# A change to a kernel

A Trainium2 kernel in Tile. Each change is traced through the code before it is run; then its result is given, and at the end why.

## The inputs

From the reference program:

~~~python
D_MODEL = 1024
BATCH = 1
SEQ = 1024
DEPTH = 1
MEM_LEN = 256
MIX_W = 512
N_BRANCH = 3
S5_GROUP_CH = 16
S5_GROUPS = MIX_W // S5_GROUP_CH
S5_STATE = 64
GLA_HEADS = 4
GLA_DK = 64
GLA_DV = 128
GLA_GATE_RANK = 16
GLA_TAU = 16.0
GLA_CHUNK = 64
ATT_GROUPS = ((128, 1), (512, 4), (2048, 16))
ATT_HEADS_PER_GROUP = 4
N_ATT_HEADS = ATT_HEADS_PER_GROUP * len(ATT_GROUPS)
ATT_HEAD_DIM = MIX_W // ATT_HEADS_PER_GROUP
ATT_BLOCK = 128
ALIBI_MAX_EXP = 8.0
X_HEADS = 4
X_HEAD_DIM = D_MODEL // X_HEADS
D_FF = 4 * D_MODEL
RMS_EPS = 1e-6
PROJ_WIDTHS = (MIX_W,
               GLA_HEADS * GLA_DK,
               GLA_HEADS * GLA_DK,
               GLA_HEADS * GLA_DV,
               GLA_GATE_RANK,
               GLA_HEADS * GLA_DV,
               N_ATT_HEADS * ATT_HEAD_DIM,
               N_ATT_HEADS * ATT_HEAD_DIM,
               N_ATT_HEADS * ATT_HEAD_DIM,
               N_BRANCH * D_MODEL)
D_IN = sum(PROJ_WIDTHS)
~~~

The reference program's inputs, by name, type and shape:

~~~text
x: float32 [1, 1024, 1024]
mem: float32 [1, 256, 1024]
g_mix: float32 [1, 1024]
w_in: float32 [1, 1024, 9744]
s5_a_re: float32 [1, 32, 64]
s5_a_im: float32 [1, 32, 64]
s5_log_step: float32 [1, 32]
s5_b_re: float32 [1, 32, 64, 16]
s5_b_im: float32 [1, 32, 64, 16]
s5_c_re: float32 [1, 32, 16, 64]
s5_c_im: float32 [1, 32, 16, 64]
s5_d: float32 [1, 512]
w_glu: float32 [1, 512, 512]
b_glu: float32 [1, 512]
w_gla_gate: float32 [1, 16, 256]
b_gla_gate: float32 [1, 256]
g_gla_out: float32 [1, 128]
w_branch: float32 [1, 3, 512, 1024]
w_out: float32 [1, 1024, 1024]
g_mem: float32 [1024]
g_cross: float32 [1, 1024]
w_xq: float32 [1, 1024, 1024]
w_xkv: float32 [1, 1024, 2048]
w_xo: float32 [1, 1024, 1024]
g_mlp: float32 [1, 1024]
w_up: float32 [1, 1024, 4096]
w_down: float32 [1, 4096, 1024]
g_final: float32 [1024]
~~~

## The kernel

This version passes the check below. Parts that the changes do not touch are left out, as marked.

~~~python
import math
from contextlib import ExitStack
import numpy as np
import concourse.bass as bass
import concourse.tile as tile
from concourse import mybir
F32 = mybir.dt.float32
F32R = mybir.dt.float32r
U8 = mybir.dt.uint8
AF = mybir.ActivationFunctionType
ALU = mybir.AluOpType
AX = mybir.AxisListType
PSUM = bass.MemoryType.PSUM
DRAM = bass.MemoryType.DRAM
P = 128
D = 1024
SEQ = 1024
NT = SEQ // P
KD = D // P
FF = 4096
MEM = 256
EPS = 1e-6
# ... lines 23 to 26 left out
NCH = SEQ // L5
# ... lines 28 to 30 left out
NI = 6
# ... lines 32 to 34 left out
OUT = (NT, P, KD, P)
NWAIT = 2
NSUB = 2
S5_SAVED = {"GTr": [4, 128], "GTi": [4, 128], "CLr": [576], "CLi": [576], "Tz": [8, 128], "ctab": [516], "stab": [516]}
# ... lines 39 to 45 stand in the diff
GLA_LV = (0, 2, 4, 6)
GLA_OUT = (0, 2, 4, 5, 7, 9)
GLA_O1 = 4
GLA_PER = 16
GATES_EARLY = [(1, j) for j in range(4)] + [(0, j) for j in range(4)] + [(2, 0)]
MARKS = []
class Sides:
    def __init__(self):
        self.live = []
    def add(self, gen, rate):
        s = [gen, rate, 0.0]
        self.live.append(s)
        return s
    def tick(self, w=1.0):
        for s in list(self.live):
            s[2] += s[1] * w
            while s[2] >= 1.0 and s in self.live:
                s[2] -= 1.0
                self._step(s)
    def _step(self, s):
        try:
            next(s[0])
        except StopIteration:
            self.live.remove(s)
    def finish(self, s):
        while s in self.live:
            self._step(s)
def body(tc, I, out, dbg=None, stop=None):
    nc = tc.nc
    PE, V, S, G, SP = nc.tensor, nc.vector, nc.scalar, nc.gpsimd, nc.sync
    es = ExitStack()
    uid = [0]
    def T(pool, shape, tag, dt=F32, bufs=None):
        uid[0] += 1
        return pool.tile(shape, dt, tag=tag, name=f"{tag}_{uid[0]}", bufs=bufs)
    def tap(name, ap):
        if dbg is not None and name in dbg:
# ... lines 83 to 89 left out
    cst = es.enter_context(pool("cst"))
    wp = es.enter_context(pool("wp"))
    slot = es.enter_context(pool("slot"))
    ev = es.enter_context(pool("ev"))
# ... lines 94 to 99 left out
    def qtile(shape):
        return T(pq, shape, "q")
    def tt(eng, o, a, b, op):
        return eng.tensor_tensor(out=o, in0=a, in1=b, op=op)
    def mul(o, a, b, eng=None):
        return tt(eng or V, o, a, b, ALU.mult)
    def add(o, a, b, eng=None):
        return tt(eng or V, o, a, b, ALU.add)
    def sub(o, a, b, eng=None):
        return tt(eng or V, o, a, b, ALU.subtract)
    def ts(o, a, s1, op0, s2=None, op1=None, eng=None):
        kw = {} if op1 is None else dict(op1=op1)
        return (eng or V).tensor_scalar(out=o, in0=a, scalar1=s1, scalar2=s2, op0=op0, **kw)
    def stt(o, a, s, b, op0, op1):
        return V.scalar_tensor_tensor(out=o, in0=a, scalar=s, in1=b, op0=op0, op1=op1)
    def act(o, a, f, **kw):
        return S.activation(o, a, f, **kw)
    def f(ap):
        return ap.bitcast(F32)
    def split(hi, lo, src, eng=None):
        S.copy(hi, src)
        sub(lo, src, f(hi), eng=eng)
    last = [""]
    def mark(nm):
        if dbg is not None:
            MARKS.append((nm, last[0]))
    def mm(o, l, r, start=True, stop=True):
        i = PE.matmul(o, l, r, start=start, stop=stop)
        last[0] = i.ins.name if hasattr(i, 'ins') else getattr(i, 'name', '')
    npool, close_n = open_pool("n0", side="right")
    xs = []
    def p0_x(t, q):
        x = T(npool, [P, KD, P], "x", bufs=4)
        q.dma_start(x, I["x"][t])
        xs.append(x)
    p0_x(0, SP)
    gv = T(cst, [P, 5, KD], "gv")
    G.dma_start(gv, I["c_g"])
# ... lines 138 to 146 stand in the diff
    V.memset(hsum, 0.0)
    V.memset(hsum[0:64, 0:1], 1.0)
    V.memset(hsum[64:128, 1:2], 1.0)
    def tr(o, a):
        n = a.shape[0]
        PE.transpose(o, a, ident[:n, :n])
    A_hi = T(slot, [P, KD * SEQ], "A_hi", F32R)
    A_lo = T(slot, [P, KD * SEQ], "A_lo", F32R)
    H = [a.rearrange("p (k n) -> p k n", k=KD) for a in (A_hi, A_lo)]
    H2 = [a.rearrange("p (h k n) -> p h k n", h=2, k=KD) for a in (A_hi, A_lo)]
    sides = Sides()
    state = {}
    blocks = []
    def plan(src):
        blocks.append(src if isinstance(src, list) else [src])
# ... lines 162 to 164 left out
    def win(c0, n=256):
        plan(kp(w_in[:, c0:c0 + n]))
# ... lines 167 to 190 left out
    for nm, nb in (("w_out", 4), ("w_xkv", 8), ("w_xq", 4), ("w_xo", 4)):
# ... lines 192 to 199 left out
    HB = 1056
    class Stream:
# ... lines 202 to 227 left out
        def begin(self, i):
# ... lines 229 to 232 left out
            hi = T(wp, [P, 2 * HB], "whi", F32R, bufs=2)
            lo = T(wp, [P, 2 * HB], "wlo", F32R, bufs=2)
# ... lines 235 to 238 left out
        def tick(self, eng=None):
            if self.todo:
                hi, lo, q, n = self.todo.pop(0)
                a = (q % 2) * n
                split(hi, lo, self.raw[0][:, a:a + n], eng)
                if q % 2:
                    self.raw.pop(0)
                    self.load()
        def next(self, ahead=True):
            i = self.i
            self.i += 1
            while self.todo:
                self.tick()
            if ahead:
                self.begin(i + 1)
            hi, lo, k, c = self.hl.pop(i)
            return [x[:, :k * c].rearrange("p (k c) -> p k c", k=k) for x in (hi, lo)]
    ws = Stream()
# ... lines 257 to 259 left out
    def defer(fn, n=1):
# ... lines 261 to 264 left out
    def spend(ns):
        clock[0] += ns
        while clock[0] >= TICK:
            clock[0] -= TICK
            clock[1] += 1
            while late and late[0][0] <= clock[1]:
                late.pop(0)[1]()
            if clock[1] % 2 == 0:
                ws.tick()
            sides.tick()
    def gemm(ps, lhs, rhs, K):
        for k in range(K):
# ... lines 277 to 279 left out
            for d in rh.shape[1:]:
                n *= d
            ns = max(107.0, n / 2.4)
            mm(ps, lh, rh, start=(k == 0), stop=False)
            mm(ps, lh, rl, start=False, stop=False)
            mm(ps, ll, rh, start=False, stop=(k == K - 1))
            if k < K - 1:
                spend(3 * ns)
        clock[0] += 3 * ns
    def both(fn):
        return lambda k: (fn(0, k), fn(1, k))
# ... lines 291 to 348 stand in the diff
    YB_d = [T(dr, [P, 4, SEQ], f"YB_d{x}", F32R) for x in range(2)]
    M1_d = T(dr, [KD, P, SEQ], "M1_d")
    s5_d = {n: [T(dr, [P] + w, f"{n}_d{q}") for q in range(4)] for n, w in S5_SAVED.items()}
    LR = T(gin, [P, NT, 16], "LR")
    def r_evac(j, t, ps):
# ... lines 354 to 364 stand in the diff
            o = (d0 + a) % P
            mul(rg[:, a:b], rg[:, a:b], gob[:, o:o + b - a], eng=G)
            a = b
        SP.dma_start(RG_d[:, t, d0:d0 + n], rg)
    rho = T(cst, [P, 16], "rho")
    def s5a(p, prm):
# ... lines 371 to 373 left out
        are, aim, lst, dD, i32, Br, Bi, Cr, Ci = prm
        yield
        D0 = T(p, [32, N, 16], "D0")
        mul(D0, dD.unsqueeze(2).to_broadcast([32, N, 16]), i32.unsqueeze(1).to_broadcast([32, N, 16]))
# ... lines 378 to 384 left out
        act(rho, er, AF.Exp, scale=8.0)
# ... lines 386 to 452 left out
        r2c, r2s, rc, rs = t_(), t_(), t_(), t_()
        V.tensor_copy(rc, cs)
        V.tensor_copy(rs, sn)
        for _ in range(3):
# ... lines 457 to 550 left out
    def late_loads():
# ... lines 552 to 558 left out
        SP.dma_start(s5prm[1], I["s5_a_im"])
        yield
        for x in range(2):
            SP.dma_start(s5prm[2][x * 64:(x + 1) * 64, :], I["s5_log_step"][x].partition_broadcast(64))
        yield
        SP.dma_start(s5prm[3], I["s5_d"])
        SP.dma_start(s5prm[4], I["c_id16"])
        yield
        for i, nm in enumerate(("s5_b_re", "s5_b_im", "s5_c_re", "s5_c_im")):
            SP.dma_start(s5prm[5 + i], I[nm])
# ... lines 569 to 571 left out
    for i in range(N_WARM):
        mm(wps[:, :P], ones, ones)
    def p1_gemm(t, j, i):
        w = w01[j]
        ps = mtile([P, 264])
        def lhs(k):
            for fn, x in plan1.get((i, k), []):
                fn(x)
# ... lines 580 to 597 stand in the diff
    next(lload)
    gemms = []
    for t in range(NT):
        gemms += [(t, j) for j in range(2 if t < NI else 1)]
    plan1 = {}
# ... lines 603 to 618 stand in the diff
        p1_gemm(t, j, i)
        if j == 0:
            next(lload, None)
    ws.begin(2)
    for _ in lload:
        pass
    V.tensor_copy(lmask, lm32)
    close_n()
    s5ap, close_s5a = open_pool("s5a", side="right")
    sd_s5a = sides.add(s5a(s5ap, s5prm), RATE["s5prep"])
    for t in range(NI, NT):
        for _ in range(4 // (NT - NI)):
            ws.tick()
        p1_gemm(t, 1, None)
    tap("hT_hi", f(A_hi))
    def fm(w, evac, rhs, nf=2, nh=2, K=KD, width=512, mid=None):
        for h in range(nh):
            for fi in range(nf):
                if h == 1 and fi == 0 and mid is not None:
                    mid()
                ps = mtile([P, width])
                gemm(ps, both(lambda x, k: w[x][:, k, fi * P:(fi + 1) * P]), both(lambda x, k: rhs(x, k, h)), K)
                evac(fi, h, ps)
    def fmH(w, evac):
        fm(w, evac, lambda x, k, h: H[x][:, k, h * 512:(h + 1) * 512])
    def tm(w, evac, lhs, n=256, K=KD, nt=NT, pre=None):
        for t in range(nt):
            if pre is not None:
                pre(t)
# ... lines 648 to 660 stand in the diff
            if qd > 3:
                return
            for n in names:
                two = n in ("Ut", "ctab", "stab")
                t = got[qd][n] = T(p, [P, 8, P] if n == "Ut" else [P] + S5_SAVED[n], n, bufs=2 if two else 1)
# ... lines 666 to 669 left out
        for _ in range(2):
            yield
        for qd in range(4):
            cur = got[qd]
# ... lines 674 to 676 left out
            for q in range(2):
                ps = qtile([P, 4, P])
# ... lines 679 to 681 left out
                cp(Ug[:, 4 * q:4 * q + 4, :], ps)
            yield
            SS = []
            for l in ("GTr", "GTi"):
                o = qtile([P, 4, P])
                for j in range(4):
                    for x in range(2):
                        mm(o[x * 64:(x + 1) * 64, j, :], cur[l][:, j, x * 64:(x + 1) * 64], Ug[:, 2 * j + x, :])
                SS.append(o)
                yield
            Sr, Si = SS
# ... lines 693 to 699 stand in the diff
            yield
            add(Vr, Vr, va, eng=G)
            mul(Vi, Si, c1)
            sub(Vi, Vi, vb)
            yield
            load(qd + 1, ("GTr", "GTi"))
            for v in (Vr, Vi):
                for j in range(4):
                    V.tensor_tensor_scan(out=v[:, j, :], data0=rho[:, j0 + j:j0 + j + 1].to_broadcast([P, NCH]),
                                         data1=v[:, j, :], initial=0.0, op0=ALU.mult, op1=ALU.add)
                yield
            load(qd + 1, ("ctab", "stab"))
            Xr, Xi = T(p, [P, 4, NCH], "Xr"), T(p, [P, 4, NCH], "Xi")
            m = NCH - 1
            c_, s_ = ctab[:, :, 1:NCH], stab[:, :, 1:NCH]
            G.memset(Xr[:, :, 0], 0.0)
            G.memset(Xi[:, :, 0], 0.0)
            mul(va[:, :, :m], Vi[:, :, :m], s_, eng=G)
            mul(vb[:, :, :m], Vi[:, :, :m], c_, eng=G)
# ... lines 719 to 740 left out
            for q in range(2):
# ... lines 742 to 744 left out
                hi, lo = (g_.rearrange("p (c t) -> p t c", t=L5)[:, 4 * q:4 * q + 4, :] for g_ in gh)
# ... lines 746 to 790 left out
    def gla(p, B, GQ, GK, GV):
# ... lines 792 to 795 left out
        def tpair(tp, base):
# ... lines 797 to 799 left out
            def at(tick, fn):
                ev_list.append((base + tick, len(ev_list), fn))
# ... lines 802 to 809 left out
            def e1():
                mul(s["Qe"], s["Qe"], q_)
                act(s["Ke"], s["Ke"], AF.Exp, scale=1.0 / 16)
            def e2():
# ... lines 814 to 816 left out
            def e3():
                s["dg"] = dg = qtile([P, 4, 2])
# ... lines 819 to 833 left out
            def level(li, Hh, l0):
                nb = 256 // (2 * Hh)
# ... lines 836 to 871 left out
            def outp(t, o0):
# ... lines 873 to 875 left out
                def oa():
# ... lines 877 to 882 left out
                    for hp in range(2):
                        for x in range(2):
                            h = 2 * hp + x
                            mm(pu[x * 64:(x + 1) * 64, hp, :], s["KeT"][:, t * 2 + hp, x * 64:(x + 1) * 64], GV[:, tg, h * P:(h + 1) * P])
                def ob():
                    rg = r["rg"] = T(p, [P, 512], "rg")
                    SP.dma_start(rg, RG_d[:, tg, :])
                    for hp in range(2):
                        for x in range(2):
                            o = slice(x * 64, (x + 1) * 64)
                            stt(St2[o, hp, x, :], St[o, hp, x, :], eEnd[o, hp, tg:tg + 1], r["pu"][o, hp, :], ALU.mult, ALU.add)
                    st = r["st"] = T(ev, [P, 8], "gst", bufs=2)
                    jk = T(ev, [P, 512], "e1", bufs=2)
                    for h in range(4):
                        act(jk[:, h * P:(h + 1) * P], r["po"][:, h, :], AF.Square, accum_out=st[:, h:h + 1])
                    rstd(st[:, 4:8], st[:, 0:4], P, 4)
                def oc():
                    o1 = r["o1"] = T(ev, [P, 4, P], "e2", bufs=2)
                    mul(o1, r["po"], r["st"][:, 4:8].unsqueeze(2).to_broadcast([P, 4, P]))
                def od():
                    o2 = r["o1"].rearrange("p h d -> p (h d)")
                    mul(o2, o2, r["rg"], eng=G)
                def oe():
                    pt = r["pt"] = qtile([P, 4, P])
# ... lines 907 to 914 stand in the diff
                for i, fn in enumerate((oa, ob, oc, od, oe, of)):
                    at(o0 + GLA_OUT[i], fn)
            o0 = GLA_L0 + GLA_SP * 6 + GLA_LV[3] + 1
            outp(0, o0)
# ... lines 919 to 923 left out
        for tick, _, fn in ev_list:
            while now < tick:
                now += 1
                yield
            fn()
# ... lines 929 to 952 stand in the diff
        fmH(ws.next(), gate_evac(n, j))
    mark("s5a_fin")
    sides.finish(sd_s5a)
    close_s5a()
    mark("v")
# ... lines 958 to 964 stand in the diff
        mark("gla_fin")
        close_gt()
        close_gin()
        ghp, state["close_gh"] = open_pool("gh")
        GH = state["GH"] = [T(ghp, [P, 4, SEQ], f"GH{x}", F32R) for x in range(2)]
        bgl = state["bgl"] = T(ghp, [P, 4], "bgl")
        s5p, close_s5 = open_pool("s5b")
        sd_p2[1] = RATE["s5b"]
        yield from s5b(s5p, GH)
# ... lines 974 to 976 left out
    sd_p2 = sides.add(p2(), 1.0)
    mark("gates")
    for n, j in GATES_EARLY[GV_AT:]:
        fmH(ws.next(), gate_evac(n, j))
    sides.finish(sd_p2)
    GH, bgl = (state[x] for x in ("GH", "bgl"))
    ypool, close_y = open_pool("yy")
    mark("glu")
    tap("GH_hi", f(GH[0]))
    YA = [T(ypool, [P, 4, SEQ], f"YA{x}", F32R) for x in range(2)]
    def glu_evac(fi, h, ps):
        sl = slice(h * 512, (h + 1) * 512)
        sg = T(ev, [P, 512], "e1", bufs=2)
        act(sg, ps, AF.Sigmoid, bias=bgl[:, fi:fi + 1])
        y = T(ev, [P, 512], "e2", bufs=2)
        add(y, f(GH[0][:, fi, sl]), f(GH[1][:, fi, sl]))
        mul(y, y, sg)
        defer(lambda: split(YA[0][:, fi, sl], YA[1][:, fi, sl], y))
    fm(ws.next(), glu_evac, lambda x, k, h: GH[x][:, k, h * 512:(h + 1) * 512], nf=4, K=4)
    tap("YA_hi", f(YA[0]))
    def yb_load():
        for k in range(4):
            for x in range(2):
                G.dma_start(GH[x][:, k, :], YB_d[x][:, k, :])
                yield
# ... lines 1002 to 1008 stand in the diff
        pre = {}
        def fetch(i):
            if i >= len(seq):
                return
            fi, h = seq[i]
# ... lines 1014 to 1020 stand in the diff
                m = src(fi, h)
            pre[i] = (lg, m)
        look = LOOK if src is None else 2
        w = ws.next()
        for i in range(look - 1):
            fetch(i)
        for i, (fi, h) in enumerate(seq):
            fetch(i + look - 1)
            lg, m = pre.pop(i)
            if sig is None:
                act(lg, lg, AF.Sigmoid)
            else:
                lg = sig(fi, h)
            ps = mtile([P, 512])
            gemm(ps, both(lambda x, k: w[x][:, k, fi * P:(fi + 1) * P]),
# ... lines 1036 to 1042 stand in the diff
            o = T(ev, [P, 512], "e2", bufs=2)
            mul(o, ps, lg)
            add(o, o, state["m0", fi, h], eng=G)
            SP.dma_start(M1_d[4 * j + fi, :, h * 512:(h + 1) * 512], o)
        return dst
    for j in range(2):
        branch(0, j, YA, None, dst0)
        if j == 0:
            sides.finish(sd_yb)
        branch(1, j, GH, None, dst1(j))
    close_y()
    state["close_gh"]()
    mark("att")
    o0pool, close_o0 = open_pool("o0", side="right")
    opool, close_o = open_pool("o12", side="right")
    apool, close_a = open_pool("att")
# ... lines 1059 to 1064 left out
    def att(ip, g, h, q, k, v, O, st):
# ... lines 1066 to 1073 left out
        def stA(h, b):
# ... lines 1075 to 1087 left out
            pr = T(apool, [P, 256], "pr", bufs=3)[:, :n]
            act(pr, nl, AF.Exp, scale=-1.0, bias=st[:, h, 0, b:b + 1], accum_out=st[:, h, 1, b:b + 1])
            res[h, b] = (pr, kc[0] // P, n // P)
        def stB(h, b):
            pr, kb, n = res[h, b]
# ... lines 1093 to 1122 left out
    def merge(ip, O):
        Lt = []
        for _ in range(MW):
# ... lines 1126 to 1139 left out
        for _ in range(MW):
# ... lines 1141 to 1166 left out
        for _ in range(MW):
# ... lines 1168 to 1178 left out
        for _ in range(MW):
# ... lines 1180 to 1197 left out
    QS = -(float(P) ** -0.5)
    def att_side(ip, g, h, q, k, v, O, Os, st):
        yield from att(ip, g, h, q, k, v, O, st)
# ... lines 1201 to 1205 left out
    for ip in range(2):
        Os_prev, Os = Os, []
        for g in range(3):
            d = DIL[g]
            st = T(apool, [P, 2, 2, 8], "st", bufs=2)
            def qk_block(h):
                bw = 256 if g < 2 else 128
                bias = T(apool, [P, bw], "bias", bufs=2)
                SP.dma_start(bias, I["c_bias"][g, 2 * ip + h, :, 0:bw])
# ... lines 1215 to 1230 stand in the diff
                if g == 0:
                    return H[x][:, kk, b * P:(b + 1) * P]
                if g == 1:
                    r, bb = b // 2, b % 2
                    return H[x][:, kk, bb * 512 + r:(bb + 1) * 512:4]
                return H[x][:, kk, b::8]
            qk = qk_block(0)
            if prev is not None:
                sides.finish(prev)
# ... lines 1240 to 1246 stand in the diff
            Os.append(O)
            if g == 0:
                O0s.append(O)
            prev = sides.add(att_side(ip, g, 0, qk[:, 0, :], qk[:, 1, :], v, O, None, st), RATE["att"])
            qk = qk_block(1)
            sides.finish(prev)
            prev = sides.add(att_side(ip, g, 1, qk[:, 0, :], qk[:, 1, :], v, O, list(Os), st), RATE["att"])
    mark("gates2")
    prev[1] = 1.2
    def load_x(X):
        for t in range(NT):
            S.dma_start(X[:, t], I["x"][t])
            yield
    def p4():
        while prev in sides.live:
            yield
        close_a()
        xp, state["close_x"] = open_pool("xp")
        state["X"] = X = T(xp, [P, NT, KD, P], "X")
        state["sd_x"] = sides.add(load_x(X), RATE["loadx"])
        yield from merge(1, Os)
# ... lines 1268 to 1270 left out
        YC = state["YC"] = [T(yp, [P, 4, SEQ], f"YC{x}", F32R) for x in range(2)]
# ... lines 1272 to 1284 left out
    YC, X, close_y, close_x = (state[x] for x in ("YC", "X", "close_y", "close_x"))
    tap("YC_hi", f(YC[0]))
    def m_src(j):
        def src(fi, h):
            m = T(ev, [P, 512], f"e{1 + fi % 2}", bufs=2)
            SP.dma_start(m, M1_d[4 * j + fi, :, h * 512:(h + 1) * 512])
            return m
        return src
    def dst2(j):
        def dst(fi, h, ps, lg, m):
            mul(lg, ps, lg)
            add(m, lg, m, eng=G)
            defer(lambda: split(H2[0][:, h, 4 * j + fi, :], H2[1][:, h, 4 * j + fi, :], m), DEF2)
        return dst
    for j in range(2):
        branch(2, j, YC, m_src(j), dst2(j))
    sides.finish(sd_mg)
    sides.finish(state["sd_x"])
    flush()
    tap("MG_hi", f(A_hi))
    close_y()
    mark("w_out")
    kvpool, close_kv = open_pool("kv")
    KT = [T(kvpool, [P, 4, MEM], f"kv{x}") for x in range(2)]
# ... lines 1309 to 1344 stand in the diff
                for fi in range(2):
                    if j == 0 and ready is not None:
# ... lines 1347 to 1399 stand in the diff
    OX = []
    SC = 1.0 / 16
    cross = {"done": 0}
    def cross_attention():
        units = [(p, h) for p in range(4) for h in range(4)]
# ... lines 1405 to 1410 stand in the diff
            t, c = n % 2, slice(n // 2 * 512, n // 2 * 512 + 512)
            split(*(x[:, t, c] for x in VS), VM[t][:, c])
        def qsplit(u):
            if u >= len(units):
                return
            p, h = units[u]
            t = T(kvpool, [P, 2, 2, MEM], f"kv{u % 3}", F32R)
            hi, lo = t[:, 0], t[:, 1]
            q = QX[p // 2][:, 2 * h:2 * h + 2, p % 2 * 256:(p % 2 + 1) * 256]
            (G if QS_POOL else S).tensor_copy(hi, q) if QS_POOL else S.copy(hi, q)
            sub(lo, q, f(hi), eng=G)
            qs[u] = (hi, lo)
        def cA(u):
            p, h = units[u]
            qh, ql = qs.pop(u)
            ps = qtile([P, 2, MEM])
            for t in range(2):
                for i in range(2):
                    a = slice(t * P, (t + 1) * P)
                    kh, kl = (x[:, 2 * h + i, :] for x in KS)
                    mm(ps[:, t, :], qh[:, i, a], kh, start=(i == 0), stop=False)
                    mm(ps[:, t, :], qh[:, i, a], kl, start=False, stop=False)
                    mm(ps[:, t, :], ql[:, i, a], kh, start=False, stop=(i == 1))
            sc[u] = ps
        def cS(u):
            ps = sc[u]
            st = T(ev, [P, 4, 2], "cst", bufs=4)
            V.tensor_reduce(out=st[:, 0, :], in_=ps, op=ALU.max, axis=AX.X)
            ts(st[:, 1, :], st[:, 0, :], -SC, ALU.mult)
# ... lines 1440 to 1446 stand in the diff
        def cS2(u):
            pr, st = pr_[u]
            V.reciprocal(st[:, 3, :], st[:, 2, :])
            for t in range(2):
                if PR_ACT:
                    act(pr[:, t, :], pr[:, t, :], AF.Copy, scale=st[:, 3, t:t + 1])
                else:
                    ts(pr[:, t, :], pr[:, t, :], st[:, 3, t:t + 1], ALU.mult)
        def cB(u):
            pr, _ = pr_.pop(u)
            ps = qtile([P, 2, 256])
            for i in range(2):
                for t in range(2):
                    tr(ps[:, i, t * P:(t + 1) * P], pr[:, t, i * P:(i + 1) * P])
            pt_[u] = [T(ev, [P, 2, 256], nm, F32R, bufs=n) for nm, n in (("e2", 2), ("e1", 2))]
            split(*pt_[u], ps)
        def cC(u):
            p, h = units[u]
            ph, pl = pt_.pop(u)
            po = qtile([P, 2, 256])
            for dd in range(2):
                for i in range(2):
                    vh, vl = (x[:, i, h * 256 + dd * P:h * 256 + (dd + 1) * P] for x in VS)
# ... lines 1470 to 1473 left out
        def cD(u):
# ... lines 1475 to 1477 left out
            if p < 2:
                o = [x[:, 1, k, p * 256:(p + 1) * 256] for x in H2]
            else:
                if h == 0:
                    OX.append(T(cpool, [P, 2, 8, 256], f"qx{p - 2}", F32R))
                o = [OX[p - 2][:, x, k, :] for x in range(2)]
            split(*o, po)
            if h == 3:
                cross["done"] = p + 1
# ... lines 1487 to 1494 left out
        yield
        qsplit(1)
        vsplit(1)
        yield
# ... lines 1499 to 1504 stand in the diff
        for n in range(len(units) + 4):
            stage(cD, n - 4)
            qsplit(n + 2)
            stage(cA, n)
# ... lines 1509 to 1512 left out
            stage(cS2, n - 1)
            yield
            stage(cC, n - 3)
            yield
# ... lines 1517 to 1523 stand in the diff
        cross["side"][1] = RATE["cross2"]
        while cross["done"] < (2, 3, 4)[pi]:
# ... lines 1526 to 1573 stand in the diff
        a_ = acts.pop(j)
        w = ws.next()
        for a, b in (THIRDS if last else HALVES):
            ss = []
            for d in range(KD):
                ps = qtile([P, b - a])
                gemm(ps, both(lambda x, k: w[x][:, k, d * P:(d + 1) * P]),
                     both(lambda x, k: a_[x][:, k, a:b]), 2)
                c = X[:, a // P:b // P, d, :]
                if not last:
# ... lines 1584 to 1598 stand in the diff
                else:
                    state["fin"] = sides.add(g, 0.6)
        if last:
            for s in list(sides.live):
                sides.finish(s)
# ... lines 1604 to 1613 left out
def _consts():
    i = np.arange(P)
    lm = np.zeros((P, 7, 64), np.float32)
    for li, h in enumerate(LEVELS):
        nb = 64 // h
        iq = (np.arange(nb)[:, None] * 2 * h + h + np.arange(h)[None, :]).reshape(-1)
# ... lines 1620 to 1637 left out
def _layout(inp):
    a = {k: np.asarray(v) for k, v in inp.items()}
    sq = {k: (v[0] if v.shape[0] == 1 else v) for k, v in a.items()}
    for k in ("s5_a_re", "s5_a_im"):
        sq[k] = sq[k].reshape(16, 128).T
    sq["s5_log_step"] = sq["s5_log_step"].reshape(16, 2).T
    for k in ("s5_b_re", "s5_b_im"):
        sq[k] = sq[k].reshape(16, 128, 16).transpose(1, 0, 2)
    for k in ("s5_c_re", "s5_c_im"):
        sq[k] = sq[k].reshape(16, 2, 16, 64).transpose(1, 3, 0, 2).reshape(128, 16, 16)
# ... lines 1648 to 1651 left out
        sq[k] = sq[k].reshape(-1, P, KD, P).transpose(0, 3, 2, 1)
# ... lines 1653 to 1668 left out
~~~

## The check

Each version is built for the chip and then run in the instruction-level simulator with its race detector on. The run must end, and the outputs must be finite and agree with the reference within bounds. A version can fail by a data race, a semaphore race, a deadlock, NaN or inf, wrong values, a read of memory that it has not written, or a refusal by the build. The simulator fills memory that was never written with NaN and refuses most reads of bytes that still belong to an earlier tile. Tile gives a tile its slot at its first write; tiles of one tag take their slots in the order in which the code first writes them, while other ready work may be reordered; a deadlock over slots is found when the kernel is built.

## Change 1, to the kernel above

~~~diff
--- before.py
+++ after.py
@@ -39,7 +39,7 @@
 MAGIC = 12582912.0
 PI2 = (6.28125, 0.0019350051879882812, 2 * math.pi - 6.28125 - 0.0019350051879882812)
 PI_IN = float(np.nextafter(np.float32(math.pi), np.float32(0)))
-RATE = {"s5prep": 0.5, "s5a": 0.9, "gprep": 0.7, "gla": 1.0, "s5b": 1.0, "att": 0.8, "merge": 0.7, "tail": 1.8, "loadx": 0.1, "cross": 2.0, "cross2": 2.0, "norm1": 0.8, "norm2": 1.8, "yb": 0.8}
+RATE = {"s5prep": 0.5, "s5a": 0.9, "gprep": 0.7, "gla": 1.0, "s5b": 1.0, "att": 0.8, "merge": 0.7, "tail": 1.8, "loadx": 0.1, "cross": 2.0, "cross2": 2.0, "norm1": 0.8, "norm2": 1.8, "roots": 1.0, "yb": 0.8}
 GLA_PRE = (0, 2, 4, 6, 8)
 GLA_L0 = 4
 GLA_SP = 2
@@ -138,9 +138,11 @@
     ident = T(cst, [P, P], "ident")
     S.dma_start(ident, I["c_ident"])
     lmask = T(cst, [P, 7 * 64], "lmask", U8)
-    mhalf = T(cst, [P, 8], "mhalf")
+    mhalf = T(cst, [P, 16], "mhalf")
     V.memset(mhalf, -0.5)
-    act(T(cst, [P, 8], "warm"), mhalf, AF.Sigmoid)
+    act(T(cst, [P, 16], "warm"), mhalf, AF.Sigmoid)
+    RSB = T(cst, [P, SEQ], "RSB")
+    RSC = T(cst, [P, 24], "RSC")
     ones = T(cst, [P, P], "ones")
     V.memset(ones, 1.0)
     hsum = T(cst, [P, 2], "hsum")
@@ -291,58 +293,64 @@
     def rstd(r, ss, n, width):
         ts(r, ss, 1.0 / n, ALU.mult, EPS, ALU.add, eng=G)
         tt(G, r, r, mhalf[:, :width], ALU.pow)
-    def root_a(ss):
-        n = ss[0].shape[1] // P
-        ps = qtile([P, 4])
-        for t in range(n):
-            for i, a in enumerate(ss):
-                mm(ps[:, t:t + 1], a[:, t * P:(t + 1) * P], ones[:, 0:1], start=(i == 0), stop=(i == len(ss) - 1))
-        r = T(ev, [P, 4], "rs4", bufs=3)[:, :n]
-        ts(r, ps[:, :n], EPS, ALU.add)
-        tt(G, r, r, mhalf[:, :n], ALU.pow)
-        return r
-    def diag(r, dg):
+    SCN = 1.0 / 32
+    def root_a(dst, cols):
+        ps = qtile([P, 16])[:, :len(cols)]
+        for i, a in enumerate(cols):
+            for n, c in enumerate(a if isinstance(a, list) else [a]):
+                mm(ps[:, i:i + 1], c, ones[:, 0:1], start=(n == 0), stop=(not isinstance(a, list) or n == len(a) - 1))
+        ts(dst, ps, EPS, ALU.add)
+        tt(G, dst, dst, mhalf[:, :len(cols)], ALU.pow)
+    def diag(r):
         n = r.shape[1]
+        dg = T(ev, [P, 512], "e1", bufs=2)[:, :n * P]
         mul(dg.rearrange("p (t n) -> p t n", n=P), ident.unsqueeze(1).to_broadcast([P, n, P]),
             r.unsqueeze(2).to_broadcast([P, n, P]))
         return dg
-    def root_b(dg):
+    def spread(dg):
         ps = qtile([P, dg.shape[1]])
         mm(ps, ones, dg)
         return ps
-    def tile_sq(p, x, g, n=1):
+    def by_g(x, g):
+        return g.unsqueeze(2).to_broadcast([P, x.shape[1], P])
+    def tile_sq(p, x, dst, n=1):
         sq = T(p, [P, KD, P], "sq", bufs=n)
-        act(sq, x, AF.Square, scale=1.0 / 32)
-        red = T(p, [P, P], "red", bufs=2)
-        V.tensor_reduce(out=red, in_=sq.rearrange("p k n -> p n k"), op=ALU.add, axis=AX.X)
-        mul(x, x, g.unsqueeze(2).to_broadcast([P, KD, P]), eng=G)
-        return red
-    def tile_scale(x, rs):
-        for q in range(2):
-            c = x[:, 4 * q:4 * q + 4, :]
-            mul(c, c, rs.unsqueeze(1).to_broadcast([P, 4, P]))
+        act(sq, x, AF.Square, scale=SCN)
+        V.tensor_reduce(out=dst, in_=sq.rearrange("p k n -> p n k"), op=ALU.add, axis=AX.X)
     def tile_split(dst, x, t):
         for q in range(2):
             k = slice(4 * q, 4 * q + 4)
             split(dst[0][:, k, t * P:(t + 1) * P], dst[1][:, k, t * P:(t + 1) * P], x[:, k, :])
+    alt = [0]
+    def cp(o, a):
+        alt[0] ^= 1
+        if alt[0]:
+            S.copy(o, a)
+        else:
+            V.tensor_copy(o, a)
+    def cps(o, a, c):
+        alt[0] ^= 1
+        if alt[0]:
+            act(o, a, AF.Copy, scale=c)
+        else:
+            ts(o, a, c, ALU.mult)
     gin, close_gin = open_pool("gin")
     gob = T(gin, [P, P], "gob")
     lm32 = T(npool, [P, 7 * 64], "lm32")
     wg = T(gin, [16, 256], "wg")
     bg = T(gin, [P, 2], "bg")
-    hs = {}
+    xg = {}
+    def p0_g(t):
+        xg[t] = T(npool, [P, KD, P], "xg", bufs=2)
+        for q in range(2):
+            k = slice(4 * q, 4 * q + 4)
+            mul(xg[t][:, k, :], xs[t][:, k, :], by_g(xs[t][:, k, :], gv[:, 0, k]), eng=G if t else V)
     def p0_a(t):
-        hs[t] = tile_sq(npool, xs[t], gv[:, 0], 2)
+        tile_sq(npool, xs[t], RSB[:, t * P:(t + 1) * P], 2)
     def p0_m(t):
-        hs[t] = root_a([hs[t]])
-    def p0_d(t):
-        hs[t] = diag(hs[t], T(npool, [P, P], "rs", bufs=2))
-    def p0_r(t):
-        hs[t] = root_b(hs[t])
-    def p0_s(t):
-        tile_scale(xs[t], hs.pop(t))
+        root_a(RSC[:, t:t + 1], [RSB[:, t * P:(t + 1) * P]])
     def p0_b(t):
-        tile_split(H, xs[t], t)
+        tile_split(H, xg.pop(t), t)
     RG_d = T(dr, [P, NT, 512], "RG_d")
     U_d = T(dr, [P, 32, L5, 16], "U_d")
     GT_d = T(dr, [3, KD, P, SEQ], "GT_d")
@@ -354,11 +362,11 @@
         c0, n = (16, 248) if j == 0 else (0, 264)
         d0 = 0 if j == 0 else 248
         if j == 0:
-            S.copy(LR[:, t, :], ps[:, 0:16])
+            ts(LR[:, t, :], ps[:, 0:16], RSC[:, t:t + 1], ALU.mult)
         sg = T(ev, [P, 512], "e1", bufs=2)[:, :n]
-        act(sg, ps[:, c0:c0 + n], AF.Sigmoid)
+        act(sg, ps[:, c0:c0 + n], AF.Sigmoid, scale=RSC[:, t:t + 1])
         rg = T(ev, [P, 512], "e2", bufs=2)[:, :n]
-        mul(rg, ps[:, c0:c0 + n], sg)
+        stt(rg, ps[:, c0:c0 + n], RSC[:, t:t + 1], sg, ALU.mult, ALU.mult)
         a = 0
         while a < n:
             b = min(n, a + P - (d0 + a) % P)
@@ -580,18 +588,13 @@
             return [h[:, k, t * P:(t + 1) * P] for h in H]
         gemm(ps, lhs, both(lambda x, k: w[x][:, k, :]), KD)
         r_evac(j, t, ps)
+    p0_g(0)
+    p0_b(0)
+    p0_x(3, SP)
+    for _ in range(4):
+        ws.tick()
     p0_a(0)
-    ws.tick()
-    p0_m(0)
-    ws.tick()
-    p0_d(0)
-    p0_r(0)
-    p0_s(0)
-    p0_x(3, SP)
-    p0_b(0)
-    ws.tick()
-    ws.tick()
-    p0_a(1)
+    p0_g(1)
     w01 = [ws.next()]
     ws.tick()
     ws.tick()
@@ -603,16 +606,15 @@
     def at(i, k, fn, t):
         plan1.setdefault((max(i, 0), k), []).append((fn, t))
     for t in range(NT):
-        c = min(gemms.index((t, 0)), 2 * NI) - (t > 2)
+        c = gemms.index((t, 0))
         if t > 1:
-            at(c - 4, 0, p0_a, t)
+            at(c - 4, 0, p0_g, t)
         if t > 0:
-            at(c - 3, 2, p0_m, t)
-            at(c - 2, 6, p0_d, t)
-            for fn in (p0_r, p0_s, p0_b):
-                at(c - 1, 0, fn, t)
+            at(c - 2, 6, p0_a, t)
+            at(c - 1, 0, p0_b, t)
+        at(c, 4, p0_m, t)
         if t + 4 < NT:
-            at(c - 1, 0, lambda x: p0_x(x, SP), t + 4)
+            at(c - 1, 6, lambda x: p0_x(x, SP), t + 4)
     for i, (t, j) in enumerate(gemms):
         if i == 1:
             w01.append(ws.next(ahead=False))
@@ -648,13 +650,6 @@
             ps = mtile([P, n])
             gemm(ps, both(lambda x, k: lhs(x, k, t)), both(lambda x, k: w[x][:, k, :]), K)
             evac(t, ps)
-    alt = [0]
-    def cp(o, a):
-        alt[0] ^= 1
-        if alt[0]:
-            S.copy(o, a)
-        else:
-            V.tensor_copy(o, a)
     def s5b(p, GH):
         got = [{} for _ in range(5)]
         def load(qd, names):
@@ -693,7 +688,7 @@
             ctab, stab = (cur[n].rearrange("p (a b) -> p a b", a=4) for n in ("ctab", "stab"))
             c1, s1 = ctab[:, :, 1:], stab[:, :, 1:]
             Vr, Vi = T(p, [P, 4, NCH], "Vr"), T(p, [P, 4, NCH], "Vi")
-            va, vb = T(p, [P, 4, NCH], "va"), T(p, [P, 4, NCH], "vb")
+            va, vb = T(ev, [P, 4, NCH], "e1", bufs=2), T(ev, [P, 4, NCH], "e2", bufs=2)
             mul(Vr, Sr, c1)
             mul(vb, Sr, s1)
             mul(va, Si, s1)
@@ -907,8 +902,8 @@
                     for h in range(4):
                         tr(pt[:, h, :], r["o1"][:, h, :])
                 def of():
-                    hi = T(p, [P, 4, P], "sp_hi", F32R)
-                    lo = T(p, [P, 4, P], "sp_lo", F32R)
+                    hi = T(ev, [P, 4, P], "e1", F32R, bufs=2)
+                    lo = T(ev, [P, 4, P], "e2", F32R, bufs=2)
                     split(hi, lo, r["pt"])
                     for x, y in enumerate((hi, lo)):
                         G.dma_start(YB_d[x][:, :, tg * P:(tg + 1) * P], y)
@@ -929,24 +924,47 @@
     def u_evac(j):
         ub = T(gin, [P, 16, L5, 16], "GK" if j else "GQ")
         def fn(s, ps):
-            cp(ub[:, :, s, :], ps.rearrange("p (g c) -> p g c", c=16))
+            cps(ub[:, :, s, :], ps.rearrange("p (g c) -> p g c", c=16), RSC[:, 16 + s:17 + s])
             if s == L5 - 1:
                 SP.dma_start(U_d[:, 16 * j:16 * (j + 1)], ub)
         return fn
     mark("u")
+    root_a(RSC[:, 8:24], [RSB[:, b % 2 * 512 + b // 2:(b % 2 + 1) * 512:4] for b in range(8)]
+           + [RSB[:, b::8] for b in range(8)])
+    def roots(pieces, got, need):
+        for pi, (a, b) in enumerate(pieces):
+            while got["in"] < need + pi:
+                yield
+            for _ in range(NWAIT if need else 1):
+                yield
+            if need:
+                r4 = T(ev, [P, 4], "rs4", bufs=3)[:, :(b - a) // P]
+                root_a(r4, [RSB[:, t:t + P] for t in range(a, b, P)])
+                yield
+            else:
+                r4 = RSC[:, a // P:b // P]
+            dg = diag(r4)
+            yield
+            ps = spread(dg)
+            yield
+            S.copy(RSB[:, a:b], ps)
+    HALVES = [(0, 512), (512, 1024)]
+    THIRDS = [(0, 512), (512, 768), (768, 1024)]
+    sd_r = sides.add(roots(HALVES, {"in": 9}, 0), 0.5)
     for j in range(2):
         tm(ws.next(), u_evac(j), lambda x, k, s: H[x][:, k, s::L5])
+    sides.finish(sd_r)
     mark("qk")
     GQ = T(gin, [P, 2, SEQ], "GQ")
     GK = T(gin, [P, 2, SEQ], "GK")
     GV = T(gin, [P, NT, 512], "GV")
     GB = T(gin, [P, 2, SEQ], "B")
-    fmH(ws.next(), lambda fi, h, ps: act(GQ[:, fi, h * 512:(h + 1) * 512], ps, AF.Copy, scale=0.125))
-    fmH(ws.next(), lambda fi, h, ps: S.copy(GK[:, fi, h * 512:(h + 1) * 512], ps))
+    fmH(ws.next(), lambda fi, h, ps: stt(GQ[:, fi, h * 512:(h + 1) * 512], ps, 0.125, RSB[:, h * 512:(h + 1) * 512], ALU.mult, ALU.mult))
+    fmH(ws.next(), lambda fi, h, ps: mul(GK[:, fi, h * 512:(h + 1) * 512], ps, RSB[:, h * 512:(h + 1) * 512]))
     def gate_evac(n, j):
         def fn(fi, h, ps):
-            o = T(ev, [P, 512], "e3", bufs=3)
-            cp(o, ps)
+            o = T(ev, [P, 512], "e3", bufs=2)
+            mul(o, ps, RSB[:, h * 512:(h + 1) * 512])
             SP.dma_start(GT_d[n, 2 * j + fi, :, h * 512:(h + 1) * 512], o)
         return fn
     for n, j in GATES_EARLY[:GV_AT]:
@@ -958,7 +976,7 @@
     gtp, close_gt = open_pool("gtmp", side="right")
     sd_gla = [sides.add(gla_prep(gtp, GB), RATE["gprep"])] + [sides.add(gla(gtp, GB, GQ, GK, GV), RATE["gla"])]
     for j in range(2):
-        tm(ws.next(), lambda t, ps: cp(GV[:, t, 256 * j:256 * (j + 1)], ps), lambda x, k, t: H[x][:, k, t * P:(t + 1) * P])
+        tm(ws.next(), lambda t, ps: cps(GV[:, t, 256 * j:256 * (j + 1)], ps, RSC[:, t:t + 1]), lambda x, k, t: H[x][:, k, t * P:(t + 1) * P])
     def p2():
         while any(x in sides.live for x in sd_gla):
             yield
@@ -1002,7 +1020,7 @@
     sd_yb = sides.add(yb_load(), RATE["yb"])
     tap("YB_hi", f(GH[0]))
     mark("br01")
-    LOOK = 3
+    LOOK = 2
     def branch(n, j, Y, src, dst, sig=None):
         flush()
         seq = [(fi, h) for h in range(2) for fi in range(4)]
@@ -1014,7 +1032,7 @@
             sl = slice(h * 512, (h + 1) * 512)
             lg = None
             if sig is None:
-                lg = T(ev, [P, 512], "e3", bufs=3)
+                lg = T(ev, [P, 512], "e3", bufs=2)
                 SP.dma_start(lg, GT_d[n, 4 * j + fi, :, sl])
             m = None
             if src is not None:
@@ -1036,7 +1054,7 @@
                  both(lambda x, k: Y[x][:, k, h * 512:(h + 1) * 512]), 4)
             dst(fi, h, ps, lg, m)
     def dst0(fi, h, ps, lg, m):
-        m0 = state["m0", fi, h] = T(ypool, [P, 512], "m0", bufs=8)
+        m0 = state["m0", fi, h] = T(ypool, [P, 512], "m0", bufs=6) if h or fi > 1 else T(ev, [P, 512], "e1", bufs=2)
         mul(m0, ps, lg)
     def dst1(j):
         def dst(fi, h, ps, lg, m):
@@ -1215,16 +1233,17 @@
                 biases.append(bias)
                 qk = T(apool, [P, 2, SEQ], "qk", bufs=2)
                 def fn(fi, h, ps):
+                    rb = RSB[:, h * 512:(h + 1) * 512]
                     if d == 1:
                         o, i_ = qk[:, fi, h * 512:(h + 1) * 512], ps
                     else:
                         m = 512 // d
                         o = qk[:, fi, :].rearrange("p (r m) -> p r m", r=d)[:, :, h * m:(h + 1) * m]
-                        i_ = ps.rearrange("p (m r) -> p r m", r=d)
+                        i_, rb = (x.rearrange("p (m r) -> p r m", r=d) for x in (ps, rb))
                     if fi:
-                        cp(o, i_)
+                        mul(o, i_, rb)
                     else:
-                        act(o, i_, AF.Copy, scale=QS)
+                        stt(o, i_, QS, rb, ALU.mult, ALU.mult)
                 fmH(ws.next(), fn)
                 return qk
             def vl(x, kk, b):
@@ -1240,7 +1259,7 @@
                 if g == 0:
                     sd_mg = sides.add(merge(ip - 1, Os_prev), RATE["merge"])
             v = T(apool, [P, NT, 256], "av")
-            tm(ws.next(), lambda b, ps: cp(v[:, b, :], ps), vl)
+            tm(ws.next(), lambda b, ps: cps(v[:, b, :], ps, RSC[:, (0, 8, 16)[g] + b:(0, 8, 16)[g] + b + 1]), vl)
             if sd_mg is not None and g > 0:
                 sides.finish(sd_mg)
             O = T(o0pool if g == 0 else opool, [P, 2, SEQ], f"O{g}", bufs=2 if g == 0 else 1)
@@ -1309,36 +1328,38 @@
     VM = [T(kvpool, [P, D], f"kv{2 + x}") for x in range(2)]
     mpool, close_m = open_pool("mem")
     MT = [T(mpool, [P, KD, MEM], f"MT{x}", F32R) for x in range(2)]
+    SSM = T(mpool, [P, MEM], "SSM")
+    RSM = T(mpool, [P, MEM], "RSM")
+    RCM = T(mpool, [P, 2], "RCM")
     def mem_norm():
         for t in range(2):
             x = T(mpool, [P, KD, P], "x")
             G.dma_start(x, I["mem"][t])
             yield
-            red = tile_sq(mpool, x, gv[:, 1])
-            yield
-            rs = root_a([red])
-            yield
-            yield
-            rs = root_b(diag(rs, red))
-            yield
-            tile_scale(x, rs)
+            tile_sq(mpool, x, SSM[:, t * P:(t + 1) * P])
+            yield
+            mul(x, x, by_g(x, gv[:, 1]), eng=G)
             yield
             tile_split(MT, x, t)
             yield
+        root_a(RCM, [SSM[:, t * P:(t + 1) * P] for t in range(2)])
+        yield
+        dg = diag(RCM)
+        yield
+        S.copy(RSM, spread(dg))
     sd_mem = sides.add(mem_norm(), 0.2)
-    SCN = 1.0 / 32
     def tn(ap):
         return ap.rearrange("p (t n) -> p t n", n=P)
-    def residual(a, b, d, ps, SS):
+    def residual(a, b, d, ps):
         c = X[:, a // P:b // P, d, :]
         add(c, c, tn(ps))
         if d == 0:
-            act(tn(SS[:, a:b]), c, AF.Square, scale=SCN)
+            act(tn(RSB[:, a:b]), c, AF.Square, scale=SCN)
             return
-        q = T(ev, [P, 512], "e3", bufs=3)[:, :b - a]
+        q = T(ev, [P, 512], "e3", bufs=2)[:, :b - a]
         act(tn(q), c, AF.Square, scale=SCN)
-        add(SS[:, a:b], SS[:, a:b], q, eng=G)
-    def res_gemm(nb, pieces, rhs, SS, last, ready=None):
+        add(RSB[:, a:b], RSB[:, a:b], q, eng=G)
+    def res_gemm(nb, pieces, rhs, last, ready=None):
         for j in range(nb):
             w = ws.next()
             for pi, (a, b) in enumerate(pieces):
@@ -1347,53 +1368,36 @@
                         ready(pi, fi)
                     ps = mtile([P, b - a])
                     gemm(ps, both(lambda x, k: w[x][:, k, fi * P:(fi + 1) * P]), both(lambda x, k: rhs(x, k, pi)), KD)
-                    residual(a, b, 2 * j + fi, ps, SS)
-                if j == nb - 1:
-                    last(pi)
-    def norms(pieces, SS, RS, g, got):
-        for pi, (a, b) in enumerate(pieces):
-            while got["in"] <= pi:
+                    residual(a, b, 2 * j + fi, ps)
+                last(j - nb + 1, pi)
+    def xsplit(g, got, need):
+        for h in range(2):
+            for d in range(KD):
+                while got["in"] < need(h, d):
+                    yield
+                c = X[:, 4 * h:4 * h + 4, d, :]
+                hi, lo = (tn(x[:, h, d, :]) for x in H2)
+                act(hi, c, AF.Copy, scale=g[:, d:d + 1])
+                stt(lo, c, g[:, d:d + 1], f(hi), ALU.mult, ALU.subtract)
                 yield
-            for _ in range(NWAIT):
-                yield
-            rs = root_a([SS[:, a:b]])
-            yield
-            yield
-            rs = diag(rs, SS[:, a:b])
-            yield
-            rs = root_b(rs)
-            yield
-            S.copy(RS[:, a:b], rs)
-            for d in range(KD):
-                h = T(ev, [P, 512], f"e{1 + d % 2}", bufs=2)[:, :b - a]
-                stt(tn(h), X[:, a // P:b // P, d, :], g[:, d:d + 1], tn(RS[:, a:b]), ALU.mult, ALU.mult)
-                o = slice(a % 512, a % 512 + b - a)
-                hi, lo = (x[:, a // 512, d, o] for x in H2)
-                S.copy(hi, h)
-                sub(lo, h, f(hi), eng=G if d % NSUB else V)
-                yield
-            got["out"] = pi + 1
-    HALVES = [(0, 512), (512, 1024)]
-    THIRDS = [(0, 512), (512, 768), (768, 1024)]
-    def got_piece(got):
-        def fn(pi):
-            got["in"] = pi + 1
-        return fn
-    SS1 = T(mpool, [P, SEQ], "SS")
-    RS1 = T(mpool, [P, SEQ], "RS")
+            got["out"] = h + 1
     got1 = {"in": 0, "out": 0}
-    sd_n = sides.add(norms(HALVES, SS1, RS1, gv[:, 2], got1), RATE["norm1"])
-    res_gemm(4, HALVES, lambda x, k, pi: H2[x][:, pi, k, :], SS1, got_piece(got1))
+    sd_n1 = [sides.add(roots(HALVES, got1, 1), RATE["roots"]), sides.add(xsplit(gv[:, 2], got1, lambda h, d: h + 1), RATE["norm1"])]
+    def last_w_out(j, pi):
+        if j == 0:
+            got1["in"] = pi + 1
+    res_gemm(4, HALVES, lambda x, k, pi: H2[x][:, pi, k, :], last_w_out)
     sides.finish(sd_mem)
     mark("norm1")
     mark("xkv")
     for j in range(4):
-        fm(ws.next(), lambda fi, h, ps: cp(KT[j // 2][:, 2 * (j % 2) + fi, :], ps), lambda x, k, h: MT[x][:, k, :], nh=1, width=MEM)
+        fm(ws.next(), lambda fi, h, ps: mul(KT[j // 2][:, 2 * (j % 2) + fi, :], ps, RSM), lambda x, k, h: MT[x][:, k, :], nh=1, width=MEM)
     for j in range(4):
-        tm(ws.next(), lambda t, ps: cp(VM[t][:, 256 * j:256 * (j + 1)], ps),
+        tm(ws.next(), lambda t, ps: cps(VM[t][:, 256 * j:256 * (j + 1)], ps, RCM[:, t:t + 1]),
            lambda x, k, t: MT[x][:, k, t * P:(t + 1) * P], nt=2)
     close_m()
-    sides.finish(sd_n)
+    for x in sd_n1:
+        sides.finish(x)
     mark("xq")
     cpool, close_c = open_pool("crs")
     QX = [T(cpool, [P, 8, 512], f"qx{x}") for x in range(2)]
@@ -1405,6 +1409,7 @@
         KS = [a[:, :8 * MEM].rearrange("p (k m) -> p k m", k=8) for a in (A_hi, A_lo)]
         VS = [a[:, 8 * MEM:16 * MEM].rearrange("p (t d) -> p t d", t=2) for a in (A_hi, A_lo)]
         qs, sc, pr_, pt_, po_ = {}, {}, {}, {}, {}
+        prs = None
         def ksplit(h):
             split(*(x[:, 2 * h:2 * h + 2, :] for x in KS), KT[h // 2][:, 2 * (h % 2):2 * (h % 2) + 2, :])
         def vsplit(n):
@@ -1440,7 +1445,7 @@
             sc[u] = ps, st
         def cE(u):
             ps, st = sc.pop(u)
-            pr = T(ev, [P, 2, MEM], "e3", bufs=3)
+            pr = T(ev, [P, 2, MEM], "e3", bufs=2) if u % 3 == 2 else prs[:, u % 3]
             for t in range(2):
                 act(pr[:, t, :], ps[:, t, :], AF.Exp, scale=SC, bias=st[:, 1, t:t + 1], accum_out=st[:, 2, t:t + 1])
             pr_[u] = pr, st
@@ -1499,6 +1504,7 @@
         vsplit(2)
         vsplit(3)
         yield
+        prs = T(kvpool, [P, 2, 2, MEM], "kv3")
         def stage(fn, u):
             if 0 <= u < len(units):
                 fn(u)
@@ -1517,7 +1523,7 @@
     def begin_cross():
         cross["side"] = sides.add(cross_attention(), RATE["cross"])
     for j in range(4):
-        fm(ws.next(), lambda fi, h, ps: cp(QX[h][:, 2 * j + fi, :], ps),
+        fm(ws.next(), lambda fi, h, ps: mul(QX[h][:, 2 * j + fi, :], ps, RSB[:, h * 512:(h + 1) * 512]),
            lambda x, k, h: H2[x][:, h, k, :], mid=begin_cross if j == 3 else None)
     mark("cross")
     def ready(pi, fi):
@@ -1526,48 +1532,49 @@
             sides._step(cross["side"])
         if pi == 0 and fi == 0:
             mark("xo")
-    ready(0, 0)
-    SS2 = T(kvpool, [P, SEQ], "kv3")
     got2 = {"in": 0, "out": 0}
-    def last_xo(pi):
-        if pi == 0:
-            state["sd_n2"] = sides.add(norms(THIRDS, SS2, T(kvpool, [P, SEQ], "kv0"), gv[:, 3], got2), RATE["norm2"])
-        got2["in"] = pi + 1
-    res_gemm(4, THIRDS, lambda x, k, pi: OX[pi - 1][:, x, k, :] if pi else H2[x][:, 1, k, :], SS2, last_xo, ready)
+    sd_n2 = []
+    def last_xo(j, pi):
+        if j == -1 and pi == 2:
+            sd_n2.append(sides.add(xsplit(gv[:, 3], got2, lambda h, d: (0 if d < 6 else 1, 1 if d < 6 else 3)[h]), RATE["norm2"]))
+            sd_n2.append(sides.add(roots(THIRDS, got2, 1), RATE["roots"]))
+        if j == 0:
+            got2["in"] = pi + 1
+    res_gemm(4, THIRDS, lambda x, k, pi: OX[pi - 1][:, x, k, :] if pi else H2[x][:, 1, k, :], last_xo, ready)
     close_c()
     fpool, close_f = open_pool("ffn")
-    sd_n2 = state["sd_n2"]
     while got2["out"] < 1:
-        sides._step(sd_n2)
+        sides._step(sd_n2[0])
     mark("mlp")
     acts = {}
     def up(j):
         a = [T(fpool, [P, 2, SEQ], f"ac{x}", F32R, bufs=2) for x in range(2)]
         def evac(fi, h, ps):
-            r = T(ev, [P, 512], "e1", bufs=2)
-            act(r, ps, AF.Relu)
-            mul(r, r, r)
+            r = T(ev, [P, 512], "e2", bufs=2)
+            stt(r, ps, 0.0, RSB[:, h * 512:(h + 1) * 512], ALU.max, ALU.mult)
+            act(r, r, AF.Square)
             sl = slice(h * 512, (h + 1) * 512)
             defer(lambda: split(a[0][:, fi, sl], a[1][:, fi, sl], r))
         fm(ws.next(), evac, lambda x, k, h: H2[x][:, h, k, :],
-           mid=(lambda: sides.finish(sd_n2)) if j == 0 else None)
+           mid=(lambda: [sides.finish(x) for x in sd_n2]) if j == 0 else None)
         acts[j] = a
-    SS3 = T(kvpool, [P, SEQ], "kv1")
-    RS3 = T(kvpool, [P, SEQ], "kv2")
     def store(t, q, n, eng):
         k = slice(q, q + n)
         eng.dma_start(out[t][:, k, :], X[:, t, k, :])
     def fin(a, b, ss, quick):
-        r4 = root_a(ss)
-        yield
-        yield
-        ps = root_b(diag(r4, RS3[:, a:b]))
+        r4 = T(ev, [P, 4], "rs4", bufs=3)[:, :(b - a) // P]
+        root_a(r4, [[x[:, t:t + P] for x in ss] for t in range(0, b - a, P)])
+        yield
+        yield
+        dg = diag(r4)
+        yield
+        ps = spread(dg)
         yield
         for t in range(a // P, b // P):
             rs = ps[:, t * P - a:(t + 1) * P - a]
             for q in range(0, KD, 4):
-                w = [P, 4, P]
-                mul(X[:, t, q:q + 4, :], X[:, t, q:q + 4, :], rs.unsqueeze(1).to_broadcast(w), eng=V)
+                c = X[:, t, q:q + 4, :]
+                mul(c, c, rs.unsqueeze(1).to_broadcast([P, 4, P]))
                 store(t, q, 4, (SP, S)[q // 4] if quick else SP)
                 yield
     def down(j, last):
@@ -1584,15 +1591,15 @@
                     add(c, c, tn(ps))
                     continue
                 add(c, c, tn(ps))
-                q = T(ev, [P, 512], "e3", bufs=3)[:, :b - a]
+                q = T(ev, [P, 512], "e3", bufs=2)[:, :b - a]
                 if d == 0:
-                    q = SS3[:, a:b]
+                    q = RSB[:, a:b]
                 act(tn(q), c, AF.Square, scale=SCN)
                 if 0 < d < KD - 1:
-                    add(SS3[:, a:b], SS3[:, a:b], q, eng=G)
+                    add(RSB[:, a:b], RSB[:, a:b], q, eng=G)
                 ts(c, c, gv[:, 4, d:d + 1], ALU.mult)
             if last:
-                g = fin(a, b, [SS3[:, a:b], q], b == SEQ)
+                g = fin(a, b, [RSB[:, a:b], q], b == SEQ)
                 if b == SEQ:
                     for _ in g:
                         pass
~~~

### Trace

1. Hunks in order.
- `RATE` gains "roots".
- `mhalf` and "warm" widen to 16. `RSB` [P,1024] (4096 B) and `RSC` [P,24] join `cst`.
- `root_a` takes a destination and a column list; `diag` uses tag "e1"; `spread` replaces `root_b`; `tile_sq` writes a given slice; `cp` moves up and `cps` is new. Tag "xg" (2 bufs) joins `npool`.
- `r_evac` scales by `RSC`. The prologue and `plan1` are re-timed.
- `va`/`vb` in s5b and `hi`/`lo` in gla move to e1/e2.
- `u`, q, k, v, gates and attention evacuations scale by `RSC` or `RSB`. `roots` runs as a side.
- e3 drops from 3 to 2 bufs, `LOOK` from 3 to 2, and m0 to 6 bufs plus 2 in e1.
- Memory norm uses `SSM`, `RSM`, `RCM`. `norms` becomes `xsplit` plus `roots`.
- In cross, `pr` is held in `prs` (kv3) or e3. xq, MLP and `fin` use `RSB`.

2. Algebra. H now holds x·g unscaled, so every product of `w_in` needs the token's root. LR, r, u, GQ, GK, GV, gates, attention q/k and attention v all receive it in printed evacuations. The remaining gates2 evacuations are in left-out lines. In `up`, `max(ps,0)*RSB` then Square equals relu(s·z)² because s > 0.

3. `plan1` by hand. `gemms.index((t,0))` is 0,2,4,6,8,10,12,13.
- t=0: `p0_a(0)` runs in the prologue, `p0_m` at (0,4), `r_evac` after k=7.
- t=1: `p0_a` (0,6), `p0_b` (1,0), `p0_m` (2,4).
- t=4: g (4,0), a (6,6), b (7,0), m (8,4); x4 is loaded at (0,6).
- t=7: g (9,0), a (11,6), b (12,0), m (13,4); x7 is loaded at (5,6).

Each producer precedes its consumer. The two leftover j=1 gemms, for t=6 and 7, find both `RSC` columns written.

4. Does "xg" with two slots jam? g7 at (9,0) needs the slot of xg5, released by b5, also at (9,0). The loop appends t=5 before t=7, so b5 is emitted first. g6 at (8,0) follows b4 at (7,0). For x slots, x5 is loaded at (1,6) after a1 at (0,6), and x7 at (5,6) after a3 at (4,6). `p0_b(7)` precedes `close_n()`. Closed.

5. `root_a` columns. `RSB[:, b % 2 * 512 + b // 2:(b % 2 + 1) * 512:4]` has 128 elements for b//2 of 0 to 3, matching `vl` for g=1. `RSB[:, b::8]` has 128 and matches g=2 and u's `s::L5` (L5 = 8, since NCH is 128). Indices 8+b and 16+b reach 23, inside 24. Sixteen outputs fit one bank. Each group finishes before the next start, so clearing the bank's bits, as the Trainium skill's PSUM page describes for `first_mm`, harms no open sum. In `fin` the nested list starts at n=0 and stops at the last n, also sequentially.

6. `RSB` is reused for sums and then roots. Could a strided root read overwritten sums? `root_a(RSC[:, 8:24], ...)` is emitted before `sd_r` is added, and the `S.copy` into RSB is a tracked later write. `sides.finish(sd_r)` precedes the GQ evacuation. In that use `got["in"]` is 9 and need 0, so neither piece waits. `spread` gives ones.T @ diag, each root on all partitions, 512 fp32, one bank.

7. Operand legality. New `mul` and `stt` forms take at most one PSUM tensor, the other tensor being in SBUF (mostly RSB); `RSC` slices are [P,1] scalars. The vector page's quadrant warning concerns two SBUF inputs; those here all start at partition 0. GpSimd works on `xg`, `dst` and `RSB`, all SBUF; `ts(dst, ps, ...)` evacuates PSUM on the Vector engine.

8. Held e1 tiles. Branch 0 keeps m0 for h=0, fi=0 and 1 in both e1 slots until branch 1 reads them. Is any e1 tile first written between? `dst1` uses e2, gates e3, and the running side `yb_load` only DMAs. None, and the other six m0 tiles match bufs=6. For j=1 new m0 tiles follow branch 1's reads. Gla's `o1` (e2) is released by the transpose into `pt`, not by `lo` (e2), so no cycle. Printed s5b uses of va and vb need no further e1/e2 tile; lines 719 to 740 and 746 to 790 are left out.

9. e3 with two slots. With LOOK=2, fetch(0) precedes the loop, and trip i fetches i+1; at i=1 lg2 takes lg0's slot after `dst` 0 consumed it. In cross only u%3==2 uses e3, so one `pr` is held and `residual` uses the other slot. `prs` on kv3 is first written after vsplit(0..3), the last readers of VM[1]. [P,2,2,256] is 4096 B, the size of VM[1]; `prs[:, u % 3]` is indexed with 0 or 1 only.

10. norm1. `last(j - nb + 1, pi)` gives 0 on j=3, so `in` becomes 1, then 2. `xsplit` half 0 overwrites H2 half 0 only after the last w_out read of it. `roots` need+pi is 1, 2. Both are finished before xq reads RSB. Mem: `SSM` takes its sums before x is multiplied by g; `RCM` and `RSM` are written before `sides.finish(sd_mem)` returns.

11. norm2. `xsplit` starts after j=2, pi=2. Half 0, d<6 needs 0: X at d<6 is final, and KS/VS in that memory are dead, because `ready` at j=0, pi=2 drove `done` to 4, set by the last cD. Half 0, d≥6 needs 1. Half 1, d<6 needs 1, when piece 0's last read of `H2[x][:, 1, k, :]` is emitted. Half 1, d≥6 needs 3. All are safe.

12. Does up(0), h=0 read roots rather than sums? Its evacuation reads `RSB[:, 0:512]`, but `finish` of both sides comes only at h=1, and the `while got2["out"] < 1` loop steps only `xsplit`. The piece-0 copy needs six steps after `in`=1: two waits, root_a, diag, spread, copy. At rate 1.0 that is six ticks. Pieces 1 and 2 give four gemms of 8·3·107 = 2568 ns, 10272 ns together, and the first up gemm spends 7·640 = 4480 ns, so about 14.7 µs. Six ticks fit if TICK is at most about 2.4 µs. TICK is left out. The sides suggest a shorter one: gla alone spans some 84 ticks and s5b follows, within roughly 200 µs of v and gates. This looks met but is the least guarded order.

13. Tail. The last `down` overwrites RSB at d=0, which is safe if all `up` evacuations come first; the driver loop is left out, but the last down must follow the last up. In `fin`, q for d=7 holds one e3 slot until root_a and the other serves the next piece.

14. Space. cst gains about 4.2 KiB and ev loses 2 KiB. `npool` gains 8 KiB and drops about 2 KiB; s5b, gla and yy each lose about 4 KiB. The totals cannot be formed. Attention gains about 2.2 KiB.

15. Weighing. No printed line yields a fault. The riskiest access is `RSB[:, h * 512:(h + 1) * 512]` in up(0), covered by the six side steps of step 12 rather than by a `finish`; were it late, wrong values would follow. Unformed space totals are the second risk. The forecast is a pass.

Verdict before the run: it passes the check (chance of passing: 80 in 100).

### Result

The version passed the check.

## Why change 1 passed

A near version deadlocked:

~~~text
DeadlockException: Deadlock detected!
Tile xg_114_555 (needed by I-556, InstTensorTensor from kernel.py::103) is waiting for a slot of tag 'xg' of pool 'n0' (bufs=2); all of that tag's slots are held by xg_104_470, xg_113_552.
If the tiles on a line above must be live at the same time, raise bufs= for their tag or give some of them another tag.
  line 1672, in kernel: with tile.TileContext(nc) as tc:
~~~

From that version to this one:

~~~diff
--- before.py
+++ after.py
@@ -607,5 +607,5 @@
         plan1.setdefault((max(i, 0), k), []).append((fn, t))
     for t in range(NT):
-        c = min(gemms.index((t, 0)), 2 * NI)
+        c = gemms.index((t, 0))
         if t > 1:
             at(c - 4, 0, p0_g, t)
~~~

The easiest place to break was the tag "xg": `T(npool, [P, KD, P], "xg", bufs=2)` is filled by `p0_g(t)` and last read by `p0_b(t)`.

With `NI` = 6, `gemms.index((t, 0))` gives 10, 12 and 13 for t = 5, 6, 7. So b5 and g7 both fall at (9, 0). The `plan1` list runs in the order of appending, t=5 before t=7, so b5 stands before the first write of the eighth xg tile. g6 at (8, 0) likewise follows b4 at (7, 0). At no point are three xg tiles open.

The near version had `c = min(gemms.index((t, 0)), 2 * NI)`, which caps t=7 at 12. Then g6 and g7 both stand at (8, 0), while b5 still waits for (9, 0): xg5 and xg6 fill both slots when g7 needs a third. The message agrees: `xg_114_555` waits, and `xg_104_470` and `xg_113_552` hold the tag. Reading them as t=7, t=5 and t=6 is likely from the numbering and the plan; the message names no t, nor what kept the holders' last readers from issuing.

The slot count and plan come from the code; that first writes of a tag follow code order is the stated Tile rule, and the deadlock comes from the message.

On a chip. No chip run of this version is shown, and a pass in the simulator leaves that open.

The trace in hindsight. The forecast was right. Step 4 decided it: it placed g7 at (9,0) behind b5, the very order the near version loses, and g6 behind b4, which the near version keeps. Step 3's indices 0,2,4,6,8,10,12,13 and its plan positions recount correctly. 

Step 12 counted six side steps correctly but guessed at `TICK`, which is left out; the pass settles that order only for this schedule in the simulator. Step 2 rested on left-out gate evacuations, step 8 on left-out s5b lines, step 13 on a left-out driver loop and step 14 on unformed totals; the build and the matching values settle these for the simulator. Step 15 named the up(0) read as riskiest and left the xg order unmentioned.

To carry over. When a prefetch stage gets its own tile tag with few slots, list the first writes and last reads in emission order through the last trips, where a `min` or clamp can bring two fills together ahead of the release that they need.
